# A change to a kernel

A Trainium2 kernel in Tile for eight cores. Each change is traced through the code before it is run; then its result is given, and at the end why.

## The inputs

From the reference program:

~~~python
D_MODEL = 1024
BATCH = 1
SEQ = 1024
DEPTH = 1
N_HEADS = 8
HEAD_DIM = 64
N_KV_HEADS = 2
GROUP = N_HEADS // N_KV_HEADS
ATTN_WIDTH = N_HEADS * HEAD_DIM
KV_WIDTH = 2 * N_KV_HEADS * HEAD_DIM
N_NSA_BRANCHES = 3
CMP_BLOCK = 32
CMP_STRIDE = 16
CMP_HIDDEN = 64
SEL_BLOCK = 64
SEL_TOP_N = 16
WINDOW = 512
Q_BLOCK = 128
POOL_GROUPS = 4
POOL_GROUP_DIM = 128
POOL_WIDTH = POOL_GROUPS * POOL_GROUP_DIM
POOL_WINDOWS = (2, 4, 8, 16)
N_MIXERS = 2
D_FF = 4 * D_MODEL
IN_WIDTH = ATTN_WIDTH + N_NSA_BRANCHES * KV_WIDTH + N_NSA_BRANCHES * N_HEADS + POOL_WIDTH + N_MIXERS * D_MODEL
EPS = 1e-6
NEG = -1e30
FORCE = 1e6
kernel_name = "nsa_pool_gated_hybrid"
_drawn_inputs = setup_float32
def setup_float32(seed: int = 0) -> dict:
    key = jax.random.key(0)
    ks = jax.random.split(key, 16)
    def nrm(k, shape, fan_in):
        return jax.random.normal(k, shape, jnp.float32) * (fan_in ** -0.5)
    def gain(k, shape):
        return 1.0 + 0.02 * jax.random.normal(k, shape, jnp.float32)
    return {
        "x": jax.random.normal(ks[0], (BATCH, SEQ, D_MODEL), jnp.float32),
        "norm1_g": gain(ks[1], (DEPTH, D_MODEL)),
        "w_in": nrm(ks[2], (DEPTH, D_MODEL, IN_WIDTH), D_MODEL),
        "cmp_pe": 0.02 * jax.random.normal(ks[3], (DEPTH, 2, CMP_BLOCK, HEAD_DIM), jnp.float32),
        "cmp_w1": nrm(ks[4], (DEPTH, 2, CMP_BLOCK, HEAD_DIM, CMP_HIDDEN), CMP_BLOCK * HEAD_DIM),
        "cmp_w2": nrm(ks[5], (DEPTH, 2, CMP_HIDDEN, HEAD_DIM), CMP_HIDDEN),
        "w_attn_proj": nrm(ks[6], (DEPTH, ATTN_WIDTH, D_MODEL), ATTN_WIDTH),
        "w_pool": nrm(ks[7], (DEPTH, POOL_GROUPS, POOL_GROUP_DIM, POOL_GROUP_DIM), POOL_GROUP_DIM),
        "pool_scale": gain(ks[8], (DEPTH, POOL_WIDTH)),
        "w_pool_proj": nrm(ks[9], (DEPTH, POOL_WIDTH, D_MODEL), POOL_WIDTH),
        "w_out": nrm(ks[10], (DEPTH, D_MODEL, D_MODEL), D_MODEL),
        "norm2_g": gain(ks[11], (DEPTH, D_MODEL)),
        "w_ff1": nrm(ks[12], (DEPTH, D_MODEL, D_FF), D_MODEL),
        "w_ff2": nrm(ks[13], (DEPTH, D_FF, D_MODEL), D_FF),
        "final_g": gain(ks[14], (D_MODEL,)),
    }
def setup_float32(seed=0):
    import zlib
    import numpy as np
    out = dict(_drawn_inputs(seed))
    spreads = {}
    factors = {'norm1_g': 4.742,
     'cmp_pe': 200.0,
     'pool_scale': 18.338,
     'norm2_g': 13.312,
     'final_g': 23.653}
    for name, (base, spread) in spreads.items():
        noise = np.random.default_rng([zlib.crc32(name.encode()), seed]).standard_normal(out[name].shape)
        drawn = base * np.exp(spread * noise) if base else spread * noise
        out[name] = __import__('jax').numpy.asarray(drawn.astype(out[name].dtype))
    for name, factor in factors.items():
        out[name] = (out[name] * factor).astype(out[name].dtype)
    return out
def setup_inputs():
    return {k: jnp.asarray(v).astype(jnp.bfloat16) for k, v in setup_float32(0).items()}
~~~

## The kernel

This version passes the check below. Parts that the changes do not touch are left out, as marked.

~~~python
from concourse import mybir
import concourse.bass as bass
from concourse.kernels.custom_comms.operand import DstId, remote_transfer
from concourse.libnrt import (
    TRN2_NUM_CORES_PER_NODE as NODE,
    PhysicalAddress,
    get_dma_mask_from_physical,
    logical_to_physical_core_id,
)
BF = mybir.dt.bfloat16
F32 = mybir.dt.float32
ALU = mybir.AluOpType
ACT = mybir.ActivationFunctionType
AX = mybir.AxisListType
ALL = [list(range(8))]
NEGM = -1e30
def input_shard_spec():
    every = ("core_a", "core_b", "hbm")
    return {"x": (None, every, None), "cmp_w1": (None, None, every, None, None)}
def kernel(tc, ins, outs):
    nc = tc.nc
    x_d = ins["x"][0]
# ... lines 23 to 25 left out
    with ExitStack() as es:
# ... lines 27 to 34 left out
        def big():
            return pb.tile([128, 1024], F32, name="big")
        def mm1(dt=F32):
            if dt == BF:
                return pm.tile([128, 1024], BF, name="mm1")
            return pm.tile([128, 512], F32, name="mm1")
        def one(pool, name, dt=F32):
            return pool.tile([128, 1024 if dt == BF else 512], dt, name=name)
        chain = []
        gate = []
        def sync_dep(inst, on, why):
            tc.add_manual_dep(inst.ins, on.ins.name,
                              mybir.DependencyInfo(mybir.DependencyClass.Sync, mybir.DependencyReason.DATA),
                              reason=why)
        def load(out, in_, depth=4):
            i = nc.sync.dma_start(out=out, in_=in_)
            if len(chain) >= depth:
                sync_dep(i, chain[-depth], "load pacing")
            if gate:
                sync_dep(i, gate.pop(), "exchange first")
            chain.append(i)
            return i
# ... lines 57 to 60 left out
        zeros = sb.tile([128, 512], BF, name="zeros")
        nc.vector.memset(zeros[:], 0.0)
        warm = sb.tile([128, 1], F32, name="warm")
        nc.scalar.activation(warm[:], zeros[:, 0:1], ACT.Tanh)
        x_sb = sb.tile([128, 1024], BF, name="x_sb")
        nc.sync.dma_start(out=x_sb[:], in_=x_d)
        gv = sb.tile([20, 128], BF, name="gv")
        nc.sync.dma_start(out=gv[0:8, :], in_=ins["norm1_g"][0].rearrange("(a b) -> a b", b=128))
        wa = e1.tile([128, 8, 1408], BF, name="wa")
        for c0, c1 in ((768, 1152), (0, 256), (256, 512), (512, 768), (1152, 1408)):
# ... lines 71 to 73 left out
        grow = sb.tile([1, 1024], BF, name="grow")
        nc.sync.dma_start(out=grow[:], in_=ins["final_g"][:].unsqueeze(0))
        pe_sb = sb.tile([32, 2, 64], BF, name="pe_sb")
        nc.sync.dma_start(out=pe_sb[:], in_=ins["cmp_pe"][0].rearrange("b l d -> l b d"))
        wpi = sb.tile([128, 8, 408], BF, name="wpi")
        w1s = sb.tile([128, 4, 64], BF, name="w1s")
# ... lines 80 to 83 left out
        w1g = sb.tile([128, 8, 256], BF, name="w1g")
        w1 = w1g[:].rearrange("p r (l h) -> p (r l) h", h=64)
        w2 = sb.tile([128, 64], BF, name="w2")
        def keep_warm(n):
            t = one(pf, "fill")
            for _ in range(n):
                nc.tensor.matmul(t[:, 0:512], lhsT=zeros[:, 0:128], rhs=zeros[:], start=True, stop=True)
        keep_warm(4)
        ident = sb.tile([128, 128], BF, name="ident")
        ones = sb.tile([128, 128], BF, name="ones")
        mhalf = sb.tile([128, 1], F32, name="mhalf")
        ii = e1.tile([128, 8, 2], F32, name="ii")
        aug = e1.tile([128, 3, 8, 64], BF, name="aug")
        QKt = sb.tile([128, 8, 400], BF, name="QKt")
        QK = QKt[:, :, 0:384].rearrange("p r (a b) -> p r a b", a=3)
        KC = sb.tile([128, 64], BF, name="KC")
        Tsend = e1.tile([64, 8, 400], BF, name="Tsend")
        Ts = Tsend[:, :, 0:384].rearrange("p r (a b) -> p r a b", a=3)
        Csend = e1.tile([128, 8, 128], BF, name="Csend")
        Nsend = e1.tile([128, 8, 134], BF, name="Nsend")
        C = sb.tile([128, 8, 128], BF, name="C")
        N = sb.tile([128, 8, 134], BF, name="N")
# ... lines 106 to 126 left out
        WIN = (2, 4, 8, 16)
        rec = sb.tile([128, 16], F32, name="rec")
        for c in range(16):
            nc.gpsimd.memset(rec[:, c:c + 1], 1.0 / (c + 1))
        bhs = sb.tile([128, 4, 16], BF, name="bhs")
# ... lines 132 to 137 left out
        def aug_T(k):
            t = one(po, "ops", BF) if k == 2 else mm1(BF)
            tv = t[:].rearrange("p (a b) -> p a b", a=8)
            for j in range(8):
                nc.tensor.transpose(tv[64:128, j, :], aug[:, k, j, :], ident[:])
            augT.append(tv)
        aug_T(0)
        aug_T(1)
        gT = sb.tile([128, 20], F32, name="gT")
        sq = e1.tile([128, 1024], BF, name="sq_junk")
        ss = e1.tile([128, 2], F32, name="ss_n1")
# ... lines 149 to 151 left out
        rs1 = e1.tile([128, 1], F32, name="rs_n1")
# ... lines 153 to 156 left out
        xs = e1.tile([128, 1024], BF, name="xs_n1")
        nc.vector.tensor_scalar(xs[:], x_sb[:], rs1[:], None, op0=ALU.mult)
        hT = sb.tile([128, 8, 128], BF, name="hT_n1")
        tg = one(po, "ops", BF)
        nc.tensor.transpose(tg[:, 0:8], gv[0:8, :], ident[0:8, 0:8])
        ta = pb.tile([128, 2048], BF, name="big")[:, 0:640].rearrange("p (a b) -> p a b", a=5)
        tb = one(pf, "fill", BF)[:, 0:384].rearrange("p (a b) -> p a b", a=3)
        for k in range(8):
            nc.tensor.transpose(ta[:, k, :] if k < 5 else tb[:, k - 5, :], xs[:, k * 128:(k + 1) * 128], ident[:])
        aug_T(2)
        nc.vector.tensor_copy(gT[:, 0:8], tg[:, 0:8])
        nc.vector.tensor_tensor(hT[:, 0:5, :], ta, gT[:, 0:5].unsqueeze(2).to_broadcast([128, 5, 128]), op=ALU.mult)
        for k in range(5, 8):
            nc.scalar.activation(hT[:, k, :], tb[:, k - 5, :], ACT.Copy, scale=gT[:, k:k + 1])
        nc.vector.tensor_copy(QK[64:128, :, 2, :], augT[2][64:128])
        nc.gpsimd.memset(Nsend[:], 1.0)
        tri = sb.tile([128, 128], BF, name="tri")
        nc.gpsimd.affine_select(out=tri[:], in_=zeros[:, 0:128], pattern=[[-1, 128]], compare_op=ALU.is_ge,
                                fill=NEGM, base=0, channel_multiplier=1)
        edg = sb.tile([128, 128], BF, name="edg")
        nc.gpsimd.affine_select(out=edg[:], in_=zeros[:, 0:128], pattern=[[1, 128]], compare_op=ALU.is_gt,
                                fill=NEGM, base=0, channel_multiplier=-1)
        dsel = sb.tile([128, 8], BF, name="dsel")
# ... lines 180 to 188 left out
        QC = sb.tile([128, 1024], BF, name="QC")
# ... lines 190 to 193 left out
        VC = sb.tile([128, 65], BF, name="VC")
        nc.gpsimd.memset(VC[:, 64:65], 1.0)
        mx = [sb.tile([128, 2, 8], F32, name=f"mx{i}") for i in range(4)]
        for i in range(4):
            nc.gpsimd.memset(mx[i][:], 0.0)
        def proj_T(t, n, cols):
            for k in range(8):
                nc.tensor.matmul(t[:, n * 128:(n + 1) * 128], lhsT=cols(k), rhs=hT[:, k, :],
                                 start=(k == 0), stop=(k == 7))
            return t[:, n * 128:(n + 1) * 128]
        def put(g, out, in_):
            return (nc.scalar.copy if g else nc.vector.tensor_copy)(out, in_)
        def cols(c):
            return lambda k: wa[:, k, c:c + 128]
        gth = e1.tile([128, 24], F32, name="gth")
        def proj_V(br):
            t = one(po, "ops") if br else one(pf, "fill")
            c, n = ((896, 128), (1152, 152))[br]
            for k in range(8):
                nc.tensor.matmul(t[:, 0:n], lhsT=hT[:, k, :], rhs=wa[:, k, c:c + n], start=(k == 0), stop=(k == 7))
            if br:
                nc.scalar.activation(gth[:], t[:, 128:152], ACT.Tanh, scale=0.5)
            for g in range(2):
                put(br and not g, Nsend[:, 4 * g:4 * g + 4, br * 65:br * 65 + 64],
                    t[:, g * 64:(g + 1) * 64].unsqueeze(1).to_broadcast([128, 4, 64]))
        Kc = e1.tile([64, 2, 2, 128], BF, name="Kc")
# ... lines 220 to 226 left out
        for a in range(2):
# ... lines 228 to 232 left out
            for z in range(2):
                dst = Ts[:, 4 * a + z:4 * a + 4:2, 0, :]
                if z:
                    lastT = nc.scalar.activation(dst, tv[z * 64:z * 64 + 64], ACT.Copy, scale=0.125)
                else:
                    nc.vector.tensor_scalar(dst, tv[z * 64:z * 64 + 64], 0.125, None, op0=ALU.mult)
        proj_V(0)
        Cc = e1.tile([128, 2, 128], BF, name="Cc")
# ... lines 241 to 247 left out
        u = sb.tile([128, 512], BF, name="u")
# ... lines 249 to 252 left out
        fg = sb.tile([128, 1024], BF, name="fg")
        def gains():
            for q in range(2):
                t = one(po, "ops") if q else one(pf, "fill")
                nc.tensor.matmul(t[:], lhsT=ones[0:1, :], rhs=grow[:, q * 512:(q + 1) * 512], start=True, stop=True)
                nc.scalar.copy(fg[:, q * 512:(q + 1) * 512], t[:])
                yield
        t = mm1(BF)
        nc.tensor.transpose(t[:, 0:20], gv[:], ident[0:20, 0:20])
        nc.scalar.copy(gT[:, 8:20], t[:, 8:20])
        peT = sb.tile([128, 32], BF, name="peT")
        t = mm1(BF)
        nc.tensor.transpose(t[:, 0:32], pe_sb[:].rearrange("l b d -> l (b d)"), ident[0:32, 0:32])
        nc.scalar.copy(peT[:], t[:, 0:32])
        keep_warm(4)
        lastN = nc.vector.tensor_scalar(Nsend[:, :, 130:133], gth[:].rearrange("p (h b) -> p h b", b=3), 0.5, 0.5,
                                        op0=ALU.mult, op1=ALU.add)
        with tc.collective(replica_groups=ALL, shared_outs=[QKt[0:64], C[:], N[:], w1g[:]], sems=4) as cc:
            pat = "R p S f -> S p R f"
            cc.remote_dma_broadcast_einops(QKt[0:64], Tsend[:], remote_sem=cc.sems[2], rearrange=pat)
            cc.remote_dma_broadcast_einops(C[:], Csend[:], remote_sem=cc.sems[0], rearrange=pat)
            cc.remote_dma_broadcast_einops(N[:], Nsend[:], remote_sem=cc.sems[1], rearrange=pat)
            cc.remote_dma_broadcast_einops(w1g[:], w1s[:].rearrange("p a b -> p (a b)"), remote_sem=cc.sems[3],
                                           repeat="R p f -> S p R f")
            cc.wait_inc(cc.sems[2], 16, acquire=[QKt[0:64]])
            cc.wait_inc(cc.sems[0], 16, acquire=[C[:]])
            cc.wait_inc(cc.sems[1], 16, acquire=[N[:]])
            cc.wait_inc(cc.sems[3], 16, acquire=[w1g[:]])
        gate.append(lastC)
        pid = nc.sync.partition_id()
        load(wpi[:, 2:5, :], w_in_d[:, 2:5, 1408:1816], depth=9)
        load(wpi[:, 5:8, :], w_in_d[:, 5:8, 1408:1816], depth=9)
        gate.append(lastN)
        load(w2[:], ins["cmp_w2"][0].rearrange("b h e -> (b h) e"), depth=9)
        uall = sb.tile([128, 8, 64], BF, name="uall")
        us = sb.tile([128, 8, 64], BF, name="us")
        uh = sb.tile([128, 64], BF, name="uh")
        def u_proj():
# ... lines 291 to 301 left out
            nc.scalar.copy(uh[:], t[:, 0:64])
            with tc.collective(replica_groups=ALL, shared_outs=[uall[:]], sems=1) as cc:
                cc.remote_dma_broadcast_einops(uall[:], uh[:], remote_sem=cc.sems[0], repeat="R p f -> S p R f")
                cc.wait_inc(cc.sems[0], 16, acquire=[uall[:]])
        bms = sb.tile([128, 4, 128], BF, name="bms")
        for g, w in enumerate(WIN):
            nc.gpsimd.memset(bms[:, g, :], 1.0 / w)
            nc.gpsimd.affine_select(out=bms[:, g, :], in_=bms[:, g, :], pattern=[[-1, 128]],
# ... lines 310 to 312 left out
        two = sb.tile([128, 128], BF, name="two")
        nc.gpsimd.tensor_scalar(two[:], ident[:], 2.0, None, op0=ALU.mult)
        rat = sb.tile([128, 4, 16], F32, name="rat")
        nc.gpsimd.memset(rat[:], 0.0)
        self_ = sb.tile([128, 9], F32, name="self_")
        def select():
            for b in range(2):
                nc.gpsimd.tensor_copy(self_[b * 64:b * 64 + 64, :], QKt[0:64, 0, 385:394])
            for g, w in enumerate(WIN):
                nc.gpsimd.tensor_scalar(rat[:, g, 0:w], rec[:, 0:w], float(w), -1.0, op0=ALU.mult, op1=ALU.add)
            nc.gpsimd.tensor_scalar(rat[:], rat[:], self_[:, 8:9], 1.0, op0=ALU.mult, op1=ALU.add)
            nc.gpsimd.tensor_tensor(bms[:, :, 0:16], bms[:, :, 0:16], rat[:], op=ALU.mult)
            nc.gpsimd.tensor_tensor(bms[:], bms[:], ident[:].unsqueeze(1).to_broadcast([128, 4, 128]),
                                    op=ALU.subtract)
        def halo_sel():
            nc.gpsimd.tensor_tensor(us[:], uall[:], self_[:, 0:8].unsqueeze(2).to_broadcast([128, 8, 64]), op=ALU.mult)
        wpl = sb.tile([128, 4, 128], BF, name="wpl")
        wpp = sb.tile([128, 4, 1024], BF, name="wpp")
        wap = sb.tile([128, 4, 1024], BF, name="wap")
        wsel = sb.tile([128, 8, 256], BF, name="wsel")
# ... lines 333 to 337 left out
        Cp = [sb.tile([128, 1024], BF, name=f"Cp{z}") for z in range(2)]
        for z in range(2):
            nc.gpsimd.tensor_tensor(Cp[z][:].rearrange("p (c l) -> p c l", l=16),
                                    C[:].rearrange("p r t -> p (r t)").rearrange("p (c l) -> p c l", l=16),
                                    peT[:, z * 16:z * 16 + 16].unsqueeze(1).to_broadcast([128, 64, 16]), op=ALU.add)
        hall = wp.tile([128, 8, 1024], BF, name="wbig")
        with tc.collective(replica_groups=ALL, shared_outs=[hall[:]], sems=1) as cc:
            cc.remote_dma_broadcast_einops(hall[:], hT[:].rearrange("p a b -> p (a b)"), remote_sem=cc.sems[0],
                                           repeat="R p f -> S p R f")
            cc.wait_inc(cc.sems[0], 16, acquire=[hall[:]])
        for q in range(4):
            load(wap[:, q:q + 1, :], ins["w_attn_proj"][0].rearrange("(g c) d -> c g d", c=128)[:, q:q + 1, :])
        def load_big(src_fn, name="wbig"):
            w = wp.tile([128, 8, 1024], BF, name=name)
            for q in range(8):
                load(w[:, q:q + 1, :], src_fn(q))
            return w
# ... lines 355 to 358 left out
        wf2 = [wp.tile([128, 8, 1024], BF, name="wbig") for _ in range(4)]
        PC = ((0, 512), (512, 768), (768, 1024))
        for c0, c1 in PC:
            n = 1024 // (c1 - c0)
            for m in range(4):
                for q in range(8 // n):
                    load(wf2[m][:, q * n:(q + 1) * n, c0:c1], f2v[:, m * 8 + q * n:m * 8 + (q + 1) * n, c0:c1])
        e1s.close()
        e2s = es.enter_context(ExitStack())
        e2 = e2s.enter_context(tc.sbuf_pool(name="e2", bufs=1, reuse_waits="tile"))
        hg = e2.tile([128, 64], BF, name="hg")
        nc.vector.memset(hg[:, 63:64], 0.0)
        def compress():
# ... lines 372 to 377 left out
            hx = e2.tile([128, 64], F32, name="hx")
            nc.scalar.copy(hx[:, 0:63], t[:, 0:63])
            yield
            h2_ = e2.tile([128, 64], F32, name="h2_")
            nc.vector.tensor_tensor(h2_[:, 0:63], hx[:, 0:63], hx[:, 0:63], op=ALU.mult)
            nc.vector.tensor_scalar(h2_[:, 0:63], h2_[:, 0:63], 0.044715, 1.0, op0=ALU.mult, op1=ALU.add)
            nc.vector.tensor_tensor(h2_[:, 0:63], h2_[:, 0:63], hx[:, 0:63], op=ALU.mult)
            yield
            nc.scalar.activation(h2_[:, 0:63], h2_[:, 0:63], ACT.Tanh, scale=0.7978845608028654)
            yield
            nc.vector.scalar_tensor_tensor(hg[:, 0:63], h2_[:, 0:63], 1.0, hx[:, 0:63], op0=ALU.add, op1=ALU.mult)
            yield
            t = mm1()
            nc.tensor.matmul(t[0:64, 0:64], lhsT=w2[0:64, :], rhs=hg[0:64, :], start=True, stop=True)
            t2 = mm1()
            for z in range(2):
                nc.tensor.matmul(t2[z * 64:z * 64 + 64, 64:128], lhsT=hg[64:128, :], rhs=w2[64:128, :], start=True,
                                 stop=True)
            nc.scalar.activation(KC[0:64, :], t[0:64, 0:64], ACT.Copy, scale=0.5)
            nc.scalar.activation(VC[:, 0:64], t2[:, 64:128], ACT.Copy, scale=0.5)
            yield
        slope = sb.tile([128, 1], F32, name="slope")
        nc.vector.tensor_copy(slope[64:68, :], QKt[0:4, 0, 384:385])
        nc.vector.tensor_scalar(QK[64:68, :, 0, :], QK[64:68, :, 0, :], slope[64:68, :], None, op0=ALU.mult)
        KR = 128
        def q_cmp():
            nc.vector.tensor_copy(QC[0:64, :].rearrange("p (a b) -> p a b", a=8), QK[0:64, :, 0, :])
            nc.vector.tensor_scalar(KC[64:65, :], KC[64:65, :], slope[64:65, :], None, op0=ALU.mult)
        o_all = sb.tile([128, 8, 64], BF, name="o_all")
        ocw = e2.tile([128, 8, 64], F32, name="ocw")
        def cmp_attn():
            S = big()
# ... lines 410 to 413 left out
            mc = e2.tile([128, 8], F32, name="mc")
            nc.vector.tensor_reduce(mc[:], Sv, axis=AX.X, op=ALU.max)
            nc.vector.tensor_scalar(mc[:], mc[:], -1e20, None, op0=ALU.max)
            sc = e2.tile([128, 8, 64], F32, name="sc")
            nc.vector.tensor_tensor(sc[:], Sv, mc[:].unsqueeze(2).to_broadcast([128, 8, 64]), op=ALU.subtract)
            yield
            Pc = e2.tile([128, 512], BF, name="Pc")
# ... lines 421 to 423 left out
            for a in range(4):
                nc.tensor.transpose(t[:, a * 128:(a + 1) * 128], Pc[:, a * 128:(a + 1) * 128], ident[:])
            PcT = e2.tile([128, 4, 128], BF, name="PcT")
            nc.scalar.copy(PcT[:].rearrange("p a b -> p (a b)"), t[:, 0:512])
            yield
            ob = [big()[:, 0:512].rearrange("p (a b) -> p a b", a=4) for _ in range(2)]
            for i in range(8):
                z = i % 2
                nc.tensor.matmul(ob[z][:, i // 2, 0:65], lhsT=PcT[z * 64:z * 64 + 64, i // 2, :],
                                 rhs=VC[z * 64:z * 64 + 64, :], start=True, stop=True)
            rc = e2.tile([128, 8], F32, name="rc")
            for z in range(2):
                nc.vector.tensor_scalar(rc[:, z::2], ob[z][:, :, 64], 1e-30, None, op0=ALU.max)
            nc.vector.reciprocal(rc[:], rc[:])
            nc.vector.tensor_tensor(rc[:], rc[:], N[:, :, 130], op=ALU.mult)
            for z in range(2):
                nc.vector.tensor_tensor(ocw[:, z::2, :], ob[z][:, :, 0:64],
                                        rc[:, z::2].unsqueeze(2).to_broadcast([128, 4, 64]), op=ALU.mult)
        def max_pass(hf):
            for jj in range(2):
                i = hf * 2 + jj
                if i < 4:
                    S = big()
                    n = i + 1
                    for br in range(2):
                        o = br * 512
                        nc.tensor.matmul(S[:, o:o + n * 128], lhsT=QK[0:KR, i, 0, :], rhs=QK[0:KR, 0:n, 1 + br, :],
                                         start=True, stop=False)
                        nc.tensor.matmul(S[:, o + i * 128:o + n * 128], lhsT=ident[:], rhs=tri[:], start=False, stop=True)
                    nc.vector.tensor_reduce(mx[hf][:, :, i], S[:].rearrange("p (b f) -> p b f", b=2)[:, :, 0:n * 128],
                                            axis=AX.X, op=ALU.max)
                    if jj:
                        nm = sb.tile([128, 16], BF, name=f"nm{hf}")
# ... lines 457 to 460 left out
                for br in range(2):
                    k0 = 0 if br == 0 else max(0, i - 4)
                    S = big()
                    n = i + 1 - k0
                    for c0 in range(0, n, 4):
                        cn = min(4, n - c0)
                        last = c0 + cn == n
                        edge = br == 1 and c0 == 0 and i >= 4
                        nc.tensor.matmul(S[:, c0 * 128:(c0 + cn) * 128], lhsT=QK[0:KR, i, 0, :],
                                         rhs=QK[0:KR, k0 + c0:k0 + c0 + cn, 1 + br, :], start=True,
                                         stop=not (last or edge))
                        if last:
                            nc.tensor.matmul(S[:, (n - 1) * 128:n * 128], lhsT=ident[:], rhs=tri[:], start=False,
                                             stop=not edge)
                        if edge:
                            nc.tensor.matmul(S[:, 0:128], lhsT=ident[:], rhs=edg[:], start=False, stop=True)
                    nc.vector.tensor_reduce(mx[hf][:, br, i:i + 1], S[:, 0:n * 128], axis=AX.X, op=ALU.max)
                    if jj and br:
                        nm = sb.tile([128, 16], BF, name=f"nm{hf}")
# ... lines 480 to 482 left out
            t = mm1(BF)
            nc.tensor.transpose(t[96:112, 0:128], nm[:], ident[:], tile_position=(0, 96))
            nc.vector.tensor_tensor(
                QK[96:112, hf * 2:hf * 2 + 2, 0, :],
# ... lines 487 to 489 left out
        wsum = []
        last_pv = [None]
        def exp_pass(hf):
            q_lo = hf * 2
            got = []
            for br in range(2):
                segs = []
                for kt in range(0, q_lo + 2):
                    a = max(kt, q_lo)
                    b = q_lo + 1 if br == 0 else min(q_lo + 1, kt + 4)
                    if a <= b:
                        segs.append((kt, a, b + 1))
                banks = []
                for s in sorted(segs, key=lambda s: s[1] - s[2]):
                    for bk in banks:
                        if sum(z[2] - z[1] for z in bk) + s[2] - s[1] <= 4:
                            bk.append(s)
                            break
                    else:
                        banks.append([s])
                P = e2.tile([128, len(banks) * 512], BF, name=f"P{hf}{br}")
                where = {}
                for b0, bk in enumerate(banks):
                    S = mm1()
                    off = 0
                    for kt, a, b in bk:
                        n = (b - a) * 128
                        diag = a == kt
                        edge = br == 1 and b - 1 == kt + 4
                        nc.tensor.matmul(S[:, off:off + n], lhsT=QK[0:KR, kt, 1 + br, :],
                                         rhs=QK[0:KR, a:b, 0, :], start=True, stop=not (diag or edge))
                        if diag:
                            nc.tensor.matmul(S[:, off:off + 128], lhsT=tri[:], rhs=ident[:], start=False,
                                             stop=not edge)
                        if edge:
                            nc.tensor.matmul(S[:, off + n - 128:off + n], lhsT=edg[:], rhs=ident[:], start=False,
                                             stop=True)
                        for i in range(a, b):
# ... lines 528 to 531 left out
                    yield
                got.append(where)
            ops = one(po, "ops")
            ov = ops[:, 0:260].rearrange("p (a b c) -> p a b c", a=2, b=2)
            for z in range(2):
                i = q_lo + z
                for br in range(2):
                    kts = sorted(kt for (kt, ii_) in got[br] if ii_ == i)
                    for n_, kt in enumerate(kts):
                        pv = nc.tensor.matmul(ov[:, z, br, :], lhsT=got[br][(kt, i)],
                                              rhs=N[:, kt, br * 65:br * 65 + 65], start=(n_ == 0),
                                              stop=(n_ == len(kts) - 1))
            rl = e2.tile([128, 2, 2], F32, name=f"rl{hf}")
            nc.vector.reciprocal(rl[:], ov[:, :, :, 64])
            nc.vector.tensor_tensor(rl[:], rl[:], N[:, q_lo:q_lo + 2, 131:133], op=ALU.mult)
            wt = e2.tile([128, 2, 2, 64], F32, name=f"wt{hf}")
            nc.vector.tensor_tensor(wt[:], ov[:, :, :, 0:64], rl[:].unsqueeze(3).to_broadcast([128, 2, 2, 64]),
                                    op=ALU.mult)
            nc.vector.tensor_tensor(wt[:, :, 0, :], wt[:, :, 0, :], wt[:, :, 1, :], op=ALU.add)
            wsum.append((q_lo, wt))
            last_pv[0] = pv
        def flush(eng=nc.vector):
            while wsum:
                q_lo, wt = wsum.pop(0)
                eng.tensor_tensor(o_all[:, q_lo:q_lo + 2, :], wt[:, :, 0, :], ocw[:, q_lo:q_lo + 2, :],
                                        op=ALU.add)
        th = [sb.tile([128, 8, 128], BF, name=f"th{z}") for z in range(2)]
        gsend = [sb.tile([128, 8, 128], BF, name=f"gsend{z}") for z in range(2)]
        def th_of(m, q):
            return th[q][:, m * 4:m * 4 + 4, :]
        def merge_gates():
            for ct in range(2):
                for z in range(2):
                    t = big() if ct else one(pf, "fill")
                    for k in range(8):
                        nc.tensor.matmul(t[:, 0:512], lhsT=wsel[:, k, ct * 128:(ct + 1) * 128],
                                         rhs=hall[:, z * 4:z * 4 + 4, k * 128:(k + 1) * 128], start=(k == 0), stop=(k == 7))
                        if k == 7:
                            nc.scalar.activation(gsend[ct][:, z * 4:z * 4 + 4, :],
                                                 t[:, 0:512].rearrange("p (a b) -> p a b", a=4), ACT.Tanh, scale=0.5)
                        if k % 2:
                            yield
        om = sb.tile([128, 8, 64], BF, name="om")
        swap = ExitStack()
        gates_cc = []
        om = sb.tile([128, 8, 64], BF, name="om")
        swap = ExitStack()
        swap_cc = []
        def open_swap():
            swap_cc.append(swap.enter_context(tc.collective(replica_groups=ALL, shared_outs=[th[0][:], th[1][:], om[:]], sems=3)))
        def send_even():
            swap_cc[0].remote_dma_broadcast_einops(th[0][:], gsend[0][:], remote_sem=swap_cc[0].sems[0],
                                                   rearrange="R p S f -> S p R f")
        bb = sb.tile([128, 8, 128], BF, name="bb")
        def pool_branch():
# ... lines 587 to 591 left out
            for R in range(8):
                nc.tensor.matmul(halo[:, 0:64], lhsT=ident[:], rhs=us[:, R, :], start=(R == 0), stop=(R == 7))
            hs = sb.tile([128, 4, 16], F32, name="hs")
            nc.scalar.copy(hs[:].rearrange("p a b -> p (a b)"), halo[:, 0:64])
            pT = sb.tile([128, 4, 128], BF, name="pT")
            tv = t[:, 0:512].rearrange("p (a b) -> p a b", a=4)
            nc.scalar.copy(pT[:, :, 16:128], tv[:, :, 16:128])
            nc.vector.tensor_tensor(pT[:, :, 0:16], tv[:, :, 0:16], hs[:], op=ALU.add)
            yield
            yield
# ... lines 602 to 604 left out
            yp = sb.tile([128, 4, 128], BF, name="yp")
# ... lines 606 to 609 left out
            for q in range(2):
# ... lines 611 to 617 left out
                nc.vector.scalar_tensor_tensor(bb[:, q * 4:q * 4 + 4, :], th_of(1, q), 1.0,
                                               t[:, 0:512].rearrange("p (a b) -> p a b", a=4), op0=ALU.add, op1=ALU.mult)
                yield
        def run(*streams):
            streams = [iter(x) for x in streams]
            while streams:
                for x in list(streams):
                    if next(x, run) is run:
                        streams.remove(x)
        def weave(*streams):
            nxt = sorted((lo + (i + 0.5) / n * (hi - lo) + 1e-4 * k, k)
                         for k, (x, n, lo, hi) in enumerate([(*s_, 1)[:4] for s_ in streams]) for i in range(n))
            for _, k in nxt:
                next(streams[k][0], None)
        def some(x, n):
            for _ in range(n):
                if next(x, run) is run:
                    return
                yield
        def late(n, x):
            for _ in range(n):
                yield
            yield from x
# ... lines 641 to 648 left out
        def play(score):
            for x in score.split():
                if x in calls:
                    calls[x]()
                else:
                    next(streams[x], None)
        play("m0 m0 g m1 m0 m1 g u m2 e0 u u m1 e0 m2 u e0 e1 u m2 e1 c m2 e1 c u S H B m3 c e1 m2 c m3 e1 Q e2 m3 e2 f c"
             " m3 e2 f f m3 e2 a f e2 a e2 f f a e2 f a f G F e3 f p e3 f e3 f p e3 f e3 p e3 e3 p e3")
        flush()
        cc = swap_cc[0]
        pat = "R p S f -> S p R f"
        cc.remote_dma_broadcast_einops(om[:], o_all[:], remote_sem=cc.sems[1], rearrange=pat)
        run(fill)
        cc.remote_dma_broadcast_einops(th[1][:], gsend[1][:], remote_sem=cc.sems[2], rearrange=pat)
        cc.wait_inc(cc.sems[0], 16, acquire=[th[0][:]])
        cc.wait_inc(cc.sems[1], 16, acquire=[om[:]])
        cc.wait_inc(cc.sems[2], 16, acquire=[th[1][:]])
        swap.close()
        e2s.close()
        lt = es.enter_context(tc.sbuf_pool(name="lt", bufs=1, reuse_waits="tile"))
        play("p p")
        oT = lt.tile([128, 4, 128], BF, name="oT")
# ... lines 671 to 673 left out
        for g in range(4):
            nc.tensor.transpose(tv[:, g, :], omf[:, g * 128:(g + 1) * 128], ident[:])
        nc.vector.tensor_copy(oT[:, 0:2, :], tv[:, 0:2, :])
        nc.scalar.copy(oT[:, 2:4, :], tv[:, 2:4, :])
        yT = lt.tile([128, 8, 128], BF, name="yT")
        for q in range(2):
# ... lines 680 to 687 left out
            ya = lt.tile([128, 4, 128], BF, name=f"ya{q}")
            nc.vector.scalar_tensor_tensor(ya[:], th_of(0, q), 1.0, tv, op0=ALU.add, op1=ALU.mult)
            nc.vector.tensor_tensor(yT[:, q * 4:q * 4 + 4, :], ya[:], bb[:, q * 4:q * 4 + 4, :], op=ALU.add)
        pc = ((0, 512), (512, 768), (768, 1024))
        xp = [one(po, "ops"), one(pf, "fill"), big()]
        for p, (c0, c1) in zip(xp, pc):
            nc.tensor.matmul(p[:, 0:c1 - c0], lhsT=two[:], rhs=x_sb[:, c0:c1], start=True, stop=False)
        def project(n, kh):
            c0, c1 = pc[n]
            for k in range(kh * 4, kh * 4 + 4):
                nc.tensor.matmul(xp[n][:, 0:c1 - c0], lhsT=yT[:, k, :], rhs=wo[:, 2 * (k % 4) + k // 4, c0:c1],
                                 start=False, stop=(k == 7))
        for n in range(3):
            project(n, 0)
        x2 = lt.tile([128, 1024], F32, name="x2")
        x2b = lt.tile([128, 1024], BF, name="x2b")
        h2T = lt.tile([128, 8, 128], BF, name="h2T")
        ht = [mm1(BF)[:, 0:512].rearrange("p (a b) -> p a b", a=4),
              mm1(BF)[:, 0:256].rearrange("p (a b) -> p a b", a=2),
              pb.tile([128, 2048], BF, name="big")[:, 0:256].rearrange("p (a b) -> p a b", a=2)]
        def turn(n):
            c0, c1 = pc[n]
            for k in range(c0 // 128, c1 // 128):
                nc.tensor.transpose(ht[n][:, k - c0 // 128, :], x2b[:, k * 128:(k + 1) * 128], ident[:])
        def half(eng, n, a, b):
            src = xp[n][:, a - pc[n][0]:b - pc[n][0]]
            if eng is nc.scalar:
                nc.scalar.activation(x2b[:, a:b], src, ACT.Copy, scale=0.5)
            else:
                nc.vector.tensor_scalar(x2b[:, a:b], src, 0.5, None, op0=ALU.mult)
        def gain(eng, n, ks):
            k0 = pc[n][0] // 128
            if eng is nc.scalar:
                for k in ks:
                    nc.scalar.activation(h2T[:, k, :], ht[n][:, k - k0, :], ACT.Copy, scale=gT[:, 8 + k:9 + k])
            else:
                a, b = ks[0], ks[-1] + 1
                nc.vector.tensor_tensor(h2T[:, a:b, :], ht[n][:, a - k0:b - k0, :],
                                        gT[:, 8 + a:8 + b].unsqueeze(2).to_broadcast([128, b - a, 128]), op=ALU.mult)
        project(0, 1)
        half(nc.vector, 0, 0, 256)
        half(nc.scalar, 0, 256, 512)
        project(1, 1)
        half(nc.scalar, 1, 512, 768)
        turn(0)
        project(2, 1)
        gain(nc.vector, 0, (0, 1))
        gain(nc.scalar, 0, (2, 3))
        turn(1)
        half(nc.vector, 2, 768, 1024)
        gain(nc.scalar, 1, (4, 5))
        turn(2)
        gain(nc.vector, 2, (6,))
        gain(nc.scalar, 2, (7,))
        for p, (c0, c1) in zip(xp, pc):
            nc.scalar.activation(x2[:, c0:c1], p[:, 0:c1 - c0], ACT.Copy, scale=0.5)
        def sumsq(src, n, out, eng):
            sq = lt.tile([128, 512], BF, name="sqj")
            if eng is nc.scalar:
                nc.scalar.activation(sq[:, 0:n], src, ACT.Square, scale=1.0 / 32, accum_out=out)
            else:
                nc.vector.scalar_tensor_tensor(sq[:, 0:n], src, 1.0 / 1024, src, op0=ALU.mult, op1=ALU.mult,
                                               accum_out=out)
        ss2 = lt.tile([128, 2], F32, name="ss2")
        r2 = lt.tile([128, 1], F32, name="r2")
        for q in range(2):
            sumsq(x2[:, q * 512:(q + 1) * 512], 512, ss2[:, q:q + 1], nc.vector)
        nc.vector.tensor_scalar(r2[:], ss2[:, 0:1], ss2[:, 1:2], 1e-6, op0=ALU.add, op1=ALU.add)
        nc.vector.reciprocal(r2[:], r2[:])
        fT = lt.tile([128, 32, 128], BF, name="fT")
        for j4 in range(8):
            t = mm1()
            for jj in range(4):
                j = j4 * 4 + jj
                w = wf1[j // 8]
                c = (j % 8) * 128
                for k in range(8):
                    nc.tensor.matmul(t[:, jj * 128:(jj + 1) * 128], lhsT=w[:, k, c:c + 128], rhs=h2T[:, k, :],
                                     start=(k == 0), stop=(k == 7))
            fr = lt.tile([128, 512], BF, name=f"fr{j4 % 2}")
            nc.scalar.activation(fr[:], t[:], ACT.Relu)
            if j4 == 7:
                nc.scalar.activation(warm[:], r2[:], ACT.Sqrt)
            nc.vector.tensor_tensor(fT[:, j4 * 4:j4 * 4 + 4, :].rearrange("p a b -> p (a b)"), fr[:], fr[:], op=ALU.mult)
        x3 = lt.tile([128, 1024], F32, name="x3")
        ss3 = lt.tile([128, 4], F32, name="ss3")
        xg = [lt.tile([128, c1 - c0], BF, name=f"xg{c0}") for c0, c1 in PC]
        ssum = lt.tile([128, 1], F32, name="ssum")
        for n, (c0, c1) in enumerate(PC):
            acc = big()
            for j in range(32):
                nc.tensor.matmul(acc[:, 0:c1 - c0], lhsT=fT[:, j, :], rhs=wf2[j // 8][:, j % 8, c0:c1], start=(j == 0),
                                 stop=(j == 31))
            nc.vector.scalar_tensor_tensor(x3[:, c0:c1], acc[:, 0:c1 - c0], r2[:], x2[:, c0:c1], op0=ALU.mult,
                                           op1=ALU.add)
            if n < 2:
                sumsq(x3[:, c0:c1], c1 - c0, ss3[:, n:n + 1], nc.scalar)
            else:
                sumsq(x3[:, c0:c1], c1 - c0, ss3[:, 2:3], nc.scalar)
                nc.scalar.activation(ssum[:], ss3[:, 2:3], ACT.Sqrt, bias=ss3[:, 3:4])
            nc.vector.tensor_tensor(xg[n][:, 0:c1 - c0], x3[:, c0:c1], fg[:, c0:c1], op=ALU.mult)
            if n == 1:
                nc.vector.tensor_scalar(ss3[:, 3:4], ss3[:, 0:1], ss3[:, 1:2], 1e-6, op0=ALU.add, op1=ALU.add)
        nc.vector.reciprocal(ssum[:], ssum[:])
        order.close()
        ev = lt.tile([128, 8, 1024], BF, name="ev")
        evs = lt.tile([128, 8], F32, name="evs")
        nc.gpsimd.memset(ev[:], 0.0)
        nc.gpsimd.memset(evs[:], 1.0)
        nodes = [[logical_to_physical_core_id(lg, par, trn_type="TRN2") for lg in range(NODE)] for par in range(2)]
        with tc.collective(replica_groups=ALL, shared_outs=[ev[:], evs[:]], sems=3) as cc:
            for arm in tc.SwitchCoreId([mybir.EngineType.Pool], n=NODE if nodes[0] == nodes[1] else 4 * NODE):
                phys = nodes[arm.node_id_4 & 1]
                lg = phys.index(arm.pa.phys)
                r = lg % 8
                masks = [get_dma_mask_from_physical(phys[lg - r + q], phys[lg - r]) for q in range(8)]
                if r:
                    pa = PhysicalAddress.from_phys(phys[lg - r])
                    def to0(h, src, dst):
                        return remote_transfer(dst_ids=[DstId(rid=pa.rid, pnc=pa.pnc)], dma_engine_mask=masks[r],
                                               remote_sem=cc.sems[h].sem, src=src, dst=dst)
                    for h, (c0, c1) in enumerate(PC):
                        cc.remote_dma_fused([to0(h, xg[h][:], ev[:, r, c0:c1])])
                    cc.remote_dma_fused([to0(2, ssum[:], evs[:, r:r + 1])])
                else:
                    n = sum(bin(m).count("1") for m in masks[1:])
                    cc.wait_entry_barrier(synchronizes=[ev[:], evs[:]])
                    for h, (c0, c1) in enumerate(PC):
                        cc.wait_inc(cc.sems[h], n * (2 if h == 2 else 1),
                                    acquire=[ev[:, 1:8, c0:c1]] + ([evs[:, 1:8]] if h == 2 else []))
        outr = out_d.rearrange("(r p) f -> p r f", r=8)
        ob = wp.tile([128, 8, 1024], BF, name="wbig")
        for h, (c0, c1) in enumerate(PC):
            nc.vector.tensor_scalar(ob[:, 0, c0:c1], xg[h][:], ssum[:], None, op0=ALU.mult)
        nc.sync.dma_start(out=outr[:, 0, :], in_=ob[:, 0, :])
        for r in (2, 4, 6, 1, 3, 5, 7):
            nc.vector.tensor_scalar(ob[:, r, :], ev[:, r, 0:1024], evs[:, r:r + 1], None, op0=ALU.mult)
            nc.sync.dma_start(out=outr[:, r, :], in_=ob[:, r, :])
~~~

## The check

Each version is built for the chip and then run in the instruction-level simulator with its race detector on. The run must end, and the outputs must be finite and agree with the reference within bounds. A version can fail by a data race, a semaphore race, a deadlock, NaN or inf, wrong values, a read of memory that it has not written, or a refusal by the build. The simulator fills memory that was never written with NaN and refuses most reads of bytes that still belong to an earlier tile. Tile gives a tile its slot at its first write; tiles of one tag take their slots in the order in which the code first writes them, while other ready work may be reordered; a deadlock over slots is found when the kernel is built. The race detector takes semaphore waits and drains, with what follows from them, as order. Queue order serves between TensorE's matmuls and transposes, except in the row-tile case below; on another engine it does not order a compute instruction's write after an earlier compute instruction's read, whatever the distance. It also counts as data races, when nothing orders them, two engines on one PSUM bank and 32-partition quadrant, reads included; two matmuls from different row tiles of one tiling mode into one bank and quadrant; and two Pool instructions in which different Q7 cores both read or both write the same 16 partitions, the cores being counted from each operand's start partition. A wait on an engine's compute instruction covers its earlier compute instructions. Most reads of SBUF or PSUM bytes last written under another tensor's name are refused, padding included.

## Change 1, to the kernel above

~~~diff
--- before.py
+++ after.py
@@ -752,8 +752,14 @@
         r2 = lt.tile([128, 1], F32, name="r2")
         for q in range(2):
             sumsq(x2[:, q * 512:(q + 1) * 512], 512, ss2[:, q:q + 1], nc.vector)
-        nc.vector.tensor_scalar(r2[:], ss2[:, 0:1], ss2[:, 1:2], 1e-6, op0=ALU.add, op1=ALU.add)
-        nc.vector.reciprocal(r2[:], r2[:])
+        m2 = lt.tile([128, 1], F32, name="m2")
+        nc.vector.tensor_scalar(m2[:], ss2[:, 0:1], ss2[:, 1:2], 1e-6, op0=ALU.add, op1=ALU.add)
+        nc.vector.reciprocal(r2[:], m2[:])
+        xr = lt.tile([128, 2, 256], BF, name="xr")
+        nc.vector.tensor_scalar(xr[:, 0, :], x2[:, 768:1024], m2[:], None, op0=ALU.mult)
+        nc.vector.scalar_tensor_tensor(xr[:, 1, :], x2[:, 768:1024], m2[:], xr[:, 0, :], op0=ALU.mult, op1=ALU.subtract)
+        r2s = lt.tile([128, 1], F32, name="r2s")
+        nc.vector.tensor_scalar(r2s[:], r2[:], 1.0 / 32, None, op0=ALU.mult)
         fT = lt.tile([128, 32, 128], BF, name="fT")
         for j4 in range(8):
             t = mm1()
@@ -769,33 +775,39 @@
             if j4 == 7:
                 nc.scalar.activation(warm[:], r2[:], ACT.Sqrt)
             nc.vector.tensor_tensor(fT[:, j4 * 4:j4 * 4 + 4, :].rearrange("p a b -> p (a b)"), fr[:], fr[:], op=ALU.mult)
-        x3 = lt.tile([128, 1024], F32, name="x3")
+        x3 = lt.tile([128, 768], F32, name="x3")
         ss3 = lt.tile([128, 4], F32, name="ss3")
-        xg = [lt.tile([128, c1 - c0], BF, name=f"xg{c0}") for c0, c1 in PC]
+        xg = [lt.tile([128, c1 - c0 + 2 * (c1 == 1024)], BF, name=f"xg{c0}") for c0, c1 in PC]
+        rs = xg[2][:, 256:258].bitcast(F32)
         ssum = lt.tile([128, 1], F32, name="ssum")
         for n, (c0, c1) in enumerate(PC):
             acc = big()
+            if n == 2:
+                for z in range(2):
+                    nc.tensor.matmul(acc[:, 0:256], lhsT=ident[:], rhs=xr[:, z, :], start=(z == 0), stop=False)
             for j in range(32):
-                nc.tensor.matmul(acc[:, 0:c1 - c0], lhsT=fT[:, j, :], rhs=wf2[j // 8][:, j % 8, c0:c1], start=(j == 0),
-                                 stop=(j == 31))
-            nc.vector.scalar_tensor_tensor(x3[:, c0:c1], acc[:, 0:c1 - c0], r2[:], x2[:, c0:c1], op0=ALU.mult,
-                                           op1=ALU.add)
+                nc.tensor.matmul(acc[:, 0:c1 - c0], lhsT=fT[:, j, :], rhs=wf2[j // 8][:, j % 8, c0:c1],
+                                 start=(j == 0 and n < 2), stop=(j == 31))
             if n < 2:
+                nc.vector.scalar_tensor_tensor(x3[:, c0:c1], acc[:, 0:c1 - c0], r2[:], x2[:, c0:c1], op0=ALU.mult,
+                                               op1=ALU.add)
                 sumsq(x3[:, c0:c1], c1 - c0, ss3[:, n:n + 1], nc.scalar)
+                nc.vector.tensor_tensor(xg[n][:], x3[:, c0:c1], fg[:, c0:c1], op=ALU.mult)
             else:
-                sumsq(x3[:, c0:c1], c1 - c0, ss3[:, 2:3], nc.scalar)
+                sq = lt.tile([128, 512], BF, name="sqj")
+                nc.scalar.activation(sq[:, 0:256], acc[:, 0:256], ACT.Square, scale=r2s[:], accum_out=ss3[:, 2:3])
                 nc.scalar.activation(ssum[:], ss3[:, 2:3], ACT.Sqrt, bias=ss3[:, 3:4])
-            nc.vector.tensor_tensor(xg[n][:, 0:c1 - c0], x3[:, c0:c1], fg[:, c0:c1], op=ALU.mult)
+                nc.vector.scalar_tensor_tensor(xg[n][:, 0:256], acc[:, 0:256], r2[:], fg[:, c0:c1], op0=ALU.mult,
+                                               op1=ALU.mult)
             if n == 1:
                 nc.vector.tensor_scalar(ss3[:, 3:4], ss3[:, 0:1], ss3[:, 1:2], 1e-6, op0=ALU.add, op1=ALU.add)
-        nc.vector.reciprocal(ssum[:], ssum[:])
+        nc.vector.reciprocal(rs, ssum[:])
         order.close()
-        ev = lt.tile([128, 8, 1024], BF, name="ev")
-        evs = lt.tile([128, 8], F32, name="evs")
+        ev = lt.tile([128, 8, 1026], BF, name="ev")
         nc.gpsimd.memset(ev[:], 0.0)
-        nc.gpsimd.memset(evs[:], 1.0)
+        EC = PC[:2] + ((768, 1026),)
         nodes = [[logical_to_physical_core_id(lg, par, trn_type="TRN2") for lg in range(NODE)] for par in range(2)]
-        with tc.collective(replica_groups=ALL, shared_outs=[ev[:], evs[:]], sems=3) as cc:
+        with tc.collective(replica_groups=ALL, shared_outs=[ev[:]], sems=3) as cc:
             for arm in tc.SwitchCoreId([mybir.EngineType.Pool], n=NODE if nodes[0] == nodes[1] else 4 * NODE):
                 phys = nodes[arm.node_id_4 & 1]
                 lg = phys.index(arm.pa.phys)
@@ -806,20 +818,21 @@
                     def to0(h, src, dst):
                         return remote_transfer(dst_ids=[DstId(rid=pa.rid, pnc=pa.pnc)], dma_engine_mask=masks[r],
                                                remote_sem=cc.sems[h].sem, src=src, dst=dst)
-                    for h, (c0, c1) in enumerate(PC):
+                    for h, (c0, c1) in enumerate(EC):
                         cc.remote_dma_fused([to0(h, xg[h][:], ev[:, r, c0:c1])])
-                    cc.remote_dma_fused([to0(2, ssum[:], evs[:, r:r + 1])])
                 else:
                     n = sum(bin(m).count("1") for m in masks[1:])
-                    cc.wait_entry_barrier(synchronizes=[ev[:], evs[:]])
-                    for h, (c0, c1) in enumerate(PC):
-                        cc.wait_inc(cc.sems[h], n * (2 if h == 2 else 1),
-                                    acquire=[ev[:, 1:8, c0:c1]] + ([evs[:, 1:8]] if h == 2 else []))
+                    cc.wait_entry_barrier(synchronizes=[ev[:]])
+                    for h, (c0, c1) in enumerate(EC):
+                        cc.wait_inc(cc.sems[h], n, acquire=[ev[:, 1:8, c0:c1]])
         outr = out_d.rearrange("(r p) f -> p r f", r=8)
         ob = wp.tile([128, 8, 1024], BF, name="wbig")
+        def scaled(r, src, c0, c1, by):
+            nc.vector.tensor_scalar(ob[:, r, c0:c1], src, by, None, op0=ALU.mult)
         for h, (c0, c1) in enumerate(PC):
-            nc.vector.tensor_scalar(ob[:, 0, c0:c1], xg[h][:], ssum[:], None, op0=ALU.mult)
+            scaled(0, xg[h][:, 0:c1 - c0], c0, c1, rs)
         nc.sync.dma_start(out=outr[:, 0, :], in_=ob[:, 0, :])
         for r in (2, 4, 6, 1, 3, 5, 7):
-            nc.vector.tensor_scalar(ob[:, r, :], ev[:, r, 0:1024], evs[:, r:r + 1], None, op0=ALU.mult)
-            nc.sync.dma_start(out=outr[:, r, :], in_=ob[:, r, :])
+            for c0, c1 in ((0, 512), (512, 1024)) if r == 2 else ((0, 1024),):
+                scaled(r, ev[:, r, c0:c1], c0, c1, ev[:, r, 1024:1026].bitcast(F32))
+                nc.sync.dma_start(out=outr[:, r, c0:c1], in_=ob[:, r, c0:c1])
~~~

### Trace

1. The hunks, in the diff's order.
   - Hunk 1: new `lt` tiles `m2` [128,1] F32, `xr` [128,2,256] BF and `r2s` [128,1] F32. The mean square goes to `m2`, and `r2` becomes its reciprocal.
   - Hunk 2, tiles: `x3` shrinks to 768 columns, `xg[2]` grows to 258 BF, and `rs` is an F32 view of its last two columns.
   - Hunk 2, third block: two identity matmuls open the `acc` group, the matmul start flag changes, ACT squares `acc` directly, and DVE forms `xg[2]` directly. The final reciprocal writes `rs`.
   - Hunk 2, gather: `ev` rows become 1026 BF, `evs` is gone, and `EC` replaces `PC` for the transfers.
   - Hunk 3: the separate `ssum` transfer is removed, and `sems[2]` is awaited at `n` instead of `2n`.
   - Hunk 3, tail: `scaled` reads its scalar from `rs` or from `ev[:, r, 1024:1026]`, and row 2 is stored in two halves.

2. Algebra of the third block. The old line gives `x3 = acc*r2 + x2`. With `m2 = 1/r2`, `r2*(acc + m2*x2)` is the same value up to rounding. `xr[:, 0, :]` is bf16(m2·x2). The next instruction computes `(x2 * m2) - xr[:, 0, :]`, since `op0=ALU.mult` takes the scalar and `op1=ALU.subtract` takes in1. The sign is right, and the second row holds the rounding remainder. Together they carry about 16 bits of the product, finer than the bf16 output. `lhsT=ident[:]` transposes to itself, so each matmul adds one row of `xr` unchanged.

3. Is anything read before it is written here? `x2[:, 768:1024]` comes from the third pass of `nc.scalar.activation(x2[:, c0:c1], ...)`. `m2` is written by the tensor_scalar, `r2` by the reciprocal, and `r2s` from `r2`. `warm` still reads `r2`. Both rows of `xr` are written over all 256 columns. `x3` is now touched only for n = 0 (0:512) and n = 1 (512:768), so 768 columns suffice.

4. PSUM group of `acc`.
   - n = 0: j = 0 has start true, j = 31 has stop. n = 1 is the same.
   - n = 2: z = 0 has start true over columns 0:256, and z = 1 has start false. Then j = 0 evaluates `j == 0 and n < 2` to false, the middle trip j = 16 accumulates, and j = 31 stops.
   
   Does j = 0 wipe the seed? A matmul without the first flag adds where the bit is set, and z = 0 set the bits for exactly these columns. The seed goes through TensorE, so the Trainium skill's PSUM page warning about seeds written by VectorE or ScalarE does not apply. Output is 256 fp32 = 1 KiB from the start of a bank, with all operands on 128 partitions. The seed is kept.

5. Two engines now read `acc` in its bank. ACT has `nc.scalar.activation(sq[:, 0:256], acc[:, 0:256], ACT.Square, ...)`, and DVE has `scalar_tensor_tensor(xg[n][:, 0:256], acc[:, 0:256], ...)`. The same columns in the same quadrants would collide even as reads. Does anything order them? Both reads go through one tile, and Tile serializes any same-bank pair of two engines within a tensor. The new pair therefore gets a wait. The matmul writes come before both through the same tracking.

6. Operand legality. The DVE instruction has one PSUM tensor (`acc`), one SBUF tensor (`fg`) and a pointer scalar `r2`. That respects the limit of one PSUM tensor input. All start at partition 0, so the quadrant hang rule has no mismatch. The ACT scale is a [128,1] F32 pointer, which ACTIVATE accepts, and `accum_out` is F32. The squared quantity is `acc*r2/32`, so the sum is the contribution to mean(x3²), matching the old `scale=1.0 / 32`. `ss3[:, 3:4]` is written in trip n = 1 from columns 0 and 1 plus 1e-6, before trip n = 2 uses it as bias. The new "sqj" tile comes after the earlier users of that tag in code order, and no instruction reads any of those, so the slot can be released.

7. The `rs` view. Columns 256:258 of a BF tile begin at byte 512, and the row is 516 bytes = 129 words, so the view is 4-byte aligned. The writers of `xg[2]` are the DVE instruction (0:256) and `nc.vector.reciprocal(rs, ssum[:])` (256:258). All 258 columns are written under that tile's name before `xg[h][:]` is sent. `xg[0]` is 512 wide and `xg[1]` 256, because the extra term is zero when `c1 != 1024`.

8. The transfer shapes. `EC` is (0,512), (512,768), (768,1026), with widths 512, 256 and 258, equal to the three `xg` tiles. Destination r = 1 begins its third piece at byte 2052 + 1536 = 3588, r = 4 at 9744 and r = 7 at 15900. All are multiples of 4, and every end is inside 8·2052 = 16416 bytes. These DMA operands need only element alignment.

9. Semaphore counts. Formerly each sender made two transfers on `sems[2]`, hence `2n`. The deleted line was the second, so one sender now adds its engine count once on each of `sems[0..2]`. `n` sums those counts over the seven senders, so `wait_inc(cc.sems[h], n, ...)` is met exactly, on full arrival. The removed `evs` leaves no wait behind: the third acquire covers `ev[:, 1:8, 768:1026]`, scalar included.

10. Reads of the received scalar. `ev[:, r, 1024:1026].bitcast(F32)` begins at 2052·r + 2048: 4100 for r = 1, 10256 for r = 4, 16412 for r = 7, all aligned. On core 0 the bytes are the sender's `rs`. On other cores they remain zero from `nc.gpsimd.memset(ev[:], 0.0)`, so the product is 0·0. Previously it was 0·1, the same output. Row 0 of `ev` is never read. Data and scalar both come under `ev`.

11. Could raw halves of an fp32 count as NaN? The low 16 bits of `rs`, viewed as BF, can form an exponent of all ones, and over many partitions some likely will. The only instructions that see the pair as BF are same-dtype copies by DMA and the initial memset of zero. Every arithmetic reader uses the F32 view. A cast would change the bits, but source and destination are both BF. A checker examining copied elements as BF numbers could object; no printed line shows one.

12. Tail and space. For row 2 the two trips write `ob[:, 2, 0:512]` and `ob[:, 2, 512:1024]`, each followed by a store of the same range. The other rows make one full trip. Every output column is written once. With 32-byte padding the tiles change by `m2` +32, `r2s` +32, `xr` +1024, `x3` −1024, `xg[2]` +32, `ev` +32 and `evs` −32, or about +96 bytes per partition. The total cannot be formed because lines are left out. What the `order` context does, closed by `order.close()`, is among them too.

13. Weighing. No data, count or shape fault was found. The riskiest new access is the fp32 scalar riding inside the BF transfer, closed by 4-byte offsets, full writes of `xg[2]`, and the acquire that extends to column 1026. The shared `acc` read is closed by Tile's bank serialization. The residual risk is NaN detection on raw halves, then the small space growth. The forecast is that the version passes.

Verdict before the run: it passes the check (chance of passing: 80 in 100).

### Result

The version produced NaN or inf.

~~~text
concourse.bass_interp.WorkerFailure: Worker process crashed during simulation: 8 (exit code 1)
Worker 8 raised bass_rust.NonfiniteError: xg768_1586 has 1 nan elements, 0.0030281007751937986%
~~~

## Trying a fix

Step 11 named this fault: the percentage for 1 nan element gives 33024 = 128·258 BF elements, `xg768_1586`, meaning `xg[2]`, whose last pair holds raw halves of `rs`. The repair sends finite BF numbers: a rounded value and its remainder, re-added from `ev` in F32. The third transfer stays.

~~~diff
--- before.py
+++ after.py
@@ -779,5 +779,4 @@
         ss3 = lt.tile([128, 4], F32, name="ss3")
         xg = [lt.tile([128, c1 - c0 + 2 * (c1 == 1024)], BF, name=f"xg{c0}") for c0, c1 in PC]
-        rs = xg[2][:, 256:258].bitcast(F32)
         ssum = lt.tile([128, 1], F32, name="ssum")
         for n, (c0, c1) in enumerate(PC):
@@ -802,5 +801,7 @@
             if n == 1:
                 nc.vector.tensor_scalar(ss3[:, 3:4], ss3[:, 0:1], ss3[:, 1:2], 1e-6, op0=ALU.add, op1=ALU.add)
-        nc.vector.reciprocal(rs, ssum[:])
+        nc.vector.reciprocal(ssum[:], ssum[:])
+        nc.vector.tensor_copy(xg[2][:, 256:257], ssum[:])
+        nc.vector.tensor_tensor(xg[2][:, 257:258], ssum[:], xg[2][:, 256:257], op=ALU.subtract)
         order.close()
         ev = lt.tile([128, 8, 1026], BF, name="ev")
@@ -831,8 +832,10 @@
             nc.vector.tensor_scalar(ob[:, r, c0:c1], src, by, None, op0=ALU.mult)
         for h, (c0, c1) in enumerate(PC):
-            scaled(0, xg[h][:, 0:c1 - c0], c0, c1, rs)
+            scaled(0, xg[h][:, 0:c1 - c0], c0, c1, ssum[:])
         nc.sync.dma_start(out=outr[:, 0, :], in_=ob[:, 0, :])
+        evs = lt.tile([128, 8], F32, name="evs")
+        nc.vector.tensor_tensor(evs[:, 1:8], ev[:, 1:8, 1024], ev[:, 1:8, 1025], op=ALU.add)
         for r in (2, 4, 6, 1, 3, 5, 7):
             for c0, c1 in ((0, 512), (512, 1024)) if r == 2 else ((0, 1024),):
-                scaled(r, ev[:, r, c0:c1], c0, c1, ev[:, r, 1024:1026].bitcast(F32))
+                scaled(r, ev[:, r, c0:c1], c0, c1, evs[:, r:r + 1])
                 nc.sync.dma_start(out=outr[:, r, c0:c1], in_=ob[:, r, c0:c1])
~~~

Both extra columns of `xg[2]` now hold finite BF values, and their sum keeps about 16 bits of the scale, finer than the bf16 output. The add reads columns that the third acquire covers, and the counts stay at `n`. On other cores it adds zeros. New risks are the 32 bytes of `evs` beside the other grown tiles, and a fault in the gather that the early stop hid. Both look small. Chance of passing: 88 in 100.

The patched version passed the check.

The pass confirms that the NaN came from the raw halves. The patch only quiets the check: `xg[2]` now carries two finite BF numbers, where the raw halves would also have reached their F32 readers unchanged. It adds no `wait_inc`. It was not run on a chip. It gives up the exact fp32 scale on the receiving side for about 16 bits, and adds three small DVE instructions. The one transfer and the count `n` stay. No hunk was run alone, and no other printed place needs mending.

## Why change 1 failed

The check's rule on NaN or inf decides the case, and it holds for data that is only carried. Seen as bf16, the low half of an fp32 is a NaN when bits 7 to 14 are all ones and bits 0 to 6 are not all zero, about once in 256. Before the change `ssum` and `evs` were F32 tiles, and the scale travelled between them alone.

Only the check objects. On the chip the raw halves should do no harm: a same-dtype DMA moves the bytes, and every arithmetic reader of them uses the F32 view. That is read from the code and was not run.

The trace in hindsight. Step 11 reached the cause and then dropped it. It asked whether "raw halves of an fp32" count as NaN, said some "likely will", and closed with "A checker examining copied elements as BF numbers could object; no printed line shows one." The check as stated fails a version on NaN or inf, and nothing there exempts a copy. It was assumed that only arithmetic readers matter.

The printed code had the deciding facts: `xg[2]` and `ev` are BF tiles, and the transfer uses `xg[h][:]` over all 258 columns. Working the chance out (about 1/256 per partition, 128 partitions, seven sending cores: about 3.5 cases) would have made a hit nearly sure on some core, instead of a residual risk in step 13.

Step 7 verified that the pair is written and aligned, but not what its halves are as BF. Step 13 was false where it called the fp32 scalar in the BF transfer closed: offsets, full writes and the acquire say nothing about the bit pattern that the transfer carries as BF. The arithmetic in steps 8, 9 and 12 recounts correctly, and the patched version passed with those offsets and counts.

To carry over. When an fp32 value is carried inside a bf16 tile, check which accesses still see its halves as bf16. Under a checker that scans for NaN, the low half will be NaN about once in 256 values, so the carrying tile and its transfer should be typed fp32, or the value sent as a bf16 number and its bf16 remainder.
